# Scalar engine's hand-over from the expert loop to the final RMSNorm: the wait before the activation table is switched back

A Trainium2 kernel in raw Bass, reviewed for correctness before it was run.

## The reference

~~~python
import math
import jax
import jax.numpy as jnp
from jax import lax
import numpy as np
D_MODEL = 1024
BATCH = 1
SEQ = 1024
DEPTH = 1
DEC_BATCH = 1
DEC_SEQ = 32
PAST_LEN = 2048
CHUNK = 64
D_MIX = D_MODEL
D_MLSTM = D_MIX // 2
N_MLSTM_HEADS = 4
DH = D_MLSTM // N_MLSTM_HEADS
D_POOL = D_MIX - D_MLSTM
POOL_WINDOWS = (2, 4, 8, 16)
N_POOL_GROUPS = len(POOL_WINDOWS)
D_POOL_GROUP = D_POOL // N_POOL_GROUPS
POOL_STATE = max(POOL_WINDOWS) - 1
D_IN = 4 * D_MLSTM + 2 * N_MLSTM_HEADS + D_POOL
N_EXPERT_GROUPS = 4
EXPERTS_PER_GROUP = 4
N_EXPERTS = N_EXPERT_GROUPS * EXPERTS_PER_GROUP
TOP_K_INNER = 2
D_EXPERT = 512
EPS = 1e-6
M_INIT = -1e30
kernel_name = "hymba_mlstm_multipool_hiermoe_stream_step"
def rmsnorm(x, g):
    xf = x.astype(jnp.float32)
    r = lax.rsqrt(jnp.mean(xf * xf, axis=-1, keepdims=True) + EPS)
    return (xf * r).astype(x.dtype) * g
def mlstm_chunk_step(carry, inp):
    C, n, m = carry
    q, k, v, gi, lf = inp
    L = q.shape[2]
    b = jnp.cumsum(lf, axis=-1)
    causal = jnp.tril(jnp.ones((L, L), dtype=bool))
    log_d = jnp.where(causal, b[..., :, None] - b[..., None, :] + gi[..., None, :], -jnp.inf)
    log_inter = b + m[..., None]
    m_t = jnp.maximum(log_inter, jnp.max(log_d, axis=-1))
    d = jnp.exp(log_d - m_t[..., None])
    inter = jnp.exp(log_inter - m_t)
    s = jnp.einsum('bhtd,bhsd->bhts', q, k) * d
    num = inter[..., None] * jnp.einsum('bhtd,bhdv->bhtv', q, C) + jnp.einsum('bhts,bhsv->bhtv', s, v)
    den = inter * jnp.einsum('bhtd,bhd->bht', q, n) + jnp.sum(s, axis=-1)
    h = num / jnp.maximum(jnp.abs(den), jnp.exp(-m_t))[..., None]
    m_new = m_t[..., -1]
    w_s = jnp.exp(b[..., -1:] - b + gi - m_new[..., None])
    decay = jnp.exp(b[..., -1] + m - m_new)
    C_new = decay[..., None, None] * C + jnp.einsum('bhs,bhsd,bhsv->bhdv', w_s, k, v)
    n_new = decay[..., None] * n + jnp.einsum('bhs,bhsd->bhd', w_s, k)
    return (C_new, n_new, m_new), h
def mlstm_run(q, k, v, gi, lf, C, n, m):
    L = q.shape[2]
    if L <= CHUNK:
        (C, n, m), h = mlstm_chunk_step((C, n, m), (q, k, v, gi, lf))
        return h, C, n, m
    def to_chunks(a):
        a = a.reshape(a.shape[0], a.shape[1], L // CHUNK, CHUNK, *a.shape[3:])
        return jnp.moveaxis(a, 2, 0)
    (C, n, m), hs = lax.scan(mlstm_chunk_step, (C, n, m),
                             (to_chunks(q), to_chunks(k), to_chunks(v), to_chunks(gi), to_chunks(lf)))
    h = jnp.moveaxis(hs, 0, 2).reshape(q.shape)
    return h, C, n, m
def pool_mix(u, buf, pos0, pool_w, pool_scale):
    B, L, _ = u.shape
    full = jnp.concatenate([buf.astype(u.dtype), u], axis=1)
    uf = full.astype(jnp.float32)
    cs = jnp.concatenate([jnp.zeros((B, 1, D_POOL), jnp.float32), jnp.cumsum(uf, axis=1)], axis=1)
    pos = pos0 + jnp.arange(L)
    outs = []
    for g, w in enumerate(POOL_WINDOWS):
        sl = slice(g * D_POOL_GROUP, (g + 1) * D_POOL_GROUP)
        s = cs[:, POOL_STATE + 1:POOL_STATE + 1 + L, sl] - cs[:, POOL_STATE + 1 - w:POOL_STATE + 1 - w + L, sl]
        cnt = jnp.minimum(pos + 1, w).astype(jnp.float32)
        dlt = s / cnt[None, :, None] - uf[:, POOL_STATE:, sl]
        outs.append(jnp.einsum('bld,de->ble', dlt, pool_w[g].astype(jnp.float32)))
    out = jnp.concatenate(outs, axis=-1) * pool_scale.astype(jnp.float32)
    return out.astype(u.dtype), full[:, -POOL_STATE:, :]
def hier_moe(x, w_rg, b_rg, w_re, b_re, w_gate, w_up, w_down):
    B, L, _ = x.shape
    pg = jax.nn.softmax(jnp.einsum('bld,dg->blg', x, w_rg).astype(jnp.float32) + b_rg, axis=-1)
    pg_top, g_idx = lax.top_k(pg, 1)
    le = (jnp.einsum('bld,de->ble', x, w_re).astype(jnp.float32) + b_re).reshape(B, L, N_EXPERT_GROUPS, EXPERTS_PER_GROUP)
    le = jnp.take_along_axis(le, g_idx[..., None], axis=-2)[..., 0, :]
    pe = jax.nn.softmax(le, axis=-1)
    pv, pi = lax.top_k(pe, TOP_K_INNER)
    pv = pv / jnp.sum(pv, axis=-1, keepdims=True)
    inner = jnp.einsum('blk,blke->ble', pv, jax.nn.one_hot(pi, EXPERTS_PER_GROUP, dtype=jnp.float32))
    gates = (pg_top[..., None] * jax.nn.one_hot(g_idx[..., 0], N_EXPERT_GROUPS, dtype=jnp.float32)[..., None]
             * inner[..., None, :]).reshape(B, L, N_EXPERTS).astype(x.dtype)
    y = jnp.zeros_like(x)
    for e in range(N_EXPERTS):
        hid = jax.nn.silu(x @ w_gate[e]) * (x @ w_up[e])
        y = y + gates[..., e:e + 1] * (hid @ w_down[e])
    return y
def trunk_layer(x, C, n, m, buf, pos0, norm1_g, w_in, b_gates, mh_norm_g, pool_w, pool_scale, w_out,
                norm2_g, w_rg, b_rg, w_re, b_re, w_gate, w_up, w_down):
    B, L, _ = x.shape
    H = N_MLSTM_HEADS
    h = rmsnorm(x, norm1_g)
    p = h @ w_in
    def heads(a):
        return a.reshape(B, L, H, DH).transpose(0, 2, 1, 3).astype(jnp.float32)
    q = heads(p[..., 0:D_MLSTM])
    k = heads(p[..., D_MLSTM:2 * D_MLSTM]) * (DH ** -0.5)
    v = heads(p[..., 2 * D_MLSTM:3 * D_MLSTM])
    o = p[..., 3 * D_MLSTM:4 * D_MLSTM].astype(jnp.float32)
    bg = b_gates.astype(jnp.float32)
    gi = (p[..., 4 * D_MLSTM:4 * D_MLSTM + H].astype(jnp.float32) + bg[:H]).transpose(0, 2, 1)
    lf = jax.nn.log_sigmoid(p[..., 4 * D_MLSTM + H:4 * D_MLSTM + 2 * H].astype(jnp.float32) + bg[H:]).transpose(0, 2, 1)
    u = p[..., 4 * D_MLSTM + 2 * H:]
    hm, C, n, m = mlstm_run(q, k, v, gi, lf, C, n, m)
    hm = hm * lax.rsqrt(jnp.mean(hm * hm, axis=-1, keepdims=True) + EPS)
    hm = hm.transpose(0, 2, 1, 3).reshape(B, L, D_MLSTM) * mh_norm_g.astype(jnp.float32) * jax.nn.sigmoid(o)
    hp, buf = pool_mix(u, buf, pos0, pool_w, pool_scale)
    mix = jnp.concatenate([hm.astype(x.dtype), hp], axis=-1)
    x = x + mix @ w_out
    x = x + hier_moe(rmsnorm(x, norm2_g), w_rg, b_rg, w_re, b_re, w_gate, w_up, w_down)
    return x, C, n, m, buf
def setup_inputs(seed: int = 0) -> dict:
    key = jax.random.key(seed)
    ks = jax.random.split(key, 24)
    f32 = jnp.float32
    H = N_MLSTM_HEADS
    def nrm(k, shape, scale):
        return jax.random.normal(k, shape, f32) * scale
    b_gates = jnp.concatenate([nrm(ks[8], (DEPTH, H), 0.1),
                               jnp.linspace(3.0, 6.0, H, dtype=f32)[None, :] + nrm(ks[9], (DEPTH, H), 0.1)], axis=-1)
    return {
        'x_prompt': nrm(ks[0], (BATCH, SEQ, D_MODEL), 1.0),
        'x_sample': nrm(ks[1], (DEC_BATCH, DEC_SEQ, D_MODEL), 1.0),
        'state_mlstm_C': nrm(ks[2], (DEPTH, DEC_BATCH, H, DH, DH), 0.05),
        'state_mlstm_n': nrm(ks[3], (DEPTH, DEC_BATCH, H, DH), 0.05),
        'state_mlstm_m': nrm(ks[4], (DEPTH, DEC_BATCH, H), 1.0),
        'cache_pool': nrm(ks[5], (DEPTH, DEC_BATCH, POOL_STATE, D_POOL), 1.0),
        'norm1_g': 1.0 + nrm(ks[6], (DEPTH, D_MODEL), 0.02),
        'w_in': nrm(ks[7], (DEPTH, D_MODEL, D_IN), D_MODEL ** -0.5),
        'b_gates': b_gates,
        'mh_norm_g': 1.0 + nrm(ks[10], (DEPTH, D_MLSTM), 0.02),
        'pool_w': nrm(ks[11], (DEPTH, N_POOL_GROUPS, D_POOL_GROUP, D_POOL_GROUP), D_POOL_GROUP ** -0.5),
        'pool_scale': 1.0 + nrm(ks[12], (DEPTH, D_POOL), 0.1),
        'w_out': nrm(ks[13], (DEPTH, D_MIX, D_MODEL), D_MIX ** -0.5),
        'norm2_g': 1.0 + nrm(ks[14], (DEPTH, D_MODEL), 0.02),
        'w_router_group': nrm(ks[15], (DEPTH, D_MODEL, N_EXPERT_GROUPS), D_MODEL ** -0.5),
        'b_router_group': nrm(ks[16], (DEPTH, N_EXPERT_GROUPS), 0.01),
        'w_router_expert': nrm(ks[17], (DEPTH, D_MODEL, N_EXPERTS), D_MODEL ** -0.5),
        'b_router_expert': nrm(ks[18], (DEPTH, N_EXPERTS), 0.01),
        'w_gate': nrm(ks[19], (DEPTH, N_EXPERTS, D_MODEL, D_EXPERT), D_MODEL ** -0.5),
        'w_up': nrm(ks[20], (DEPTH, N_EXPERTS, D_MODEL, D_EXPERT), D_MODEL ** -0.5),
        'w_down': nrm(ks[21], (DEPTH, N_EXPERTS, D_EXPERT, D_MODEL), D_EXPERT ** -0.5),
        'norm_f_g': 1.0 + nrm(ks[22], (D_MODEL,), 0.02),
    }
def reference(x_prompt, x_sample, state_mlstm_C, state_mlstm_n, state_mlstm_m, cache_pool,
              norm1_g, w_in, b_gates, mh_norm_g, pool_w, pool_scale, w_out, norm2_g,
              w_router_group, b_router_group, w_router_expert, b_router_expert,
              w_gate, w_up, w_down, norm_f_g):
    B = x_prompt.shape[0]
    H = N_MLSTM_HEADS
    xp, xs = x_prompt, x_sample
    Cp_l, np_l, mp_l, bp_l = [], [], [], []
    Cs_l, ns_l, ms_l, bs_l = [], [], [], []
    for l in range(DEPTH):
        lw = (norm1_g[l], w_in[l], b_gates[l], mh_norm_g[l], pool_w[l], pool_scale[l], w_out[l], norm2_g[l],
              w_router_group[l], b_router_group[l], w_router_expert[l], b_router_expert[l],
              w_gate[l], w_up[l], w_down[l])
        C0 = jnp.zeros((B, H, DH, DH), jnp.float32)
        n0 = jnp.zeros((B, H, DH), jnp.float32)
        m0 = jnp.full((B, H), M_INIT, jnp.float32)
        buf0 = jnp.zeros((B, POOL_STATE, D_POOL), xp.dtype)
        xp, Cp, np_, mp, bp = trunk_layer(xp, C0, n0, m0, buf0, 0, *lw)
        xs, Cs, ns, ms, bs = trunk_layer(xs, state_mlstm_C[l].astype(jnp.float32), state_mlstm_n[l].astype(jnp.float32),
                                         state_mlstm_m[l].astype(jnp.float32), cache_pool[l], PAST_LEN, *lw)
        Cp_l.append(Cp); np_l.append(np_); mp_l.append(mp); bp_l.append(bp)
        Cs_l.append(Cs); ns_l.append(ns); ms_l.append(ms); bs_l.append(bs)
    y_prompt = rmsnorm(xp, norm_f_g)
    y_sample = rmsnorm(xs, norm_f_g)
    return (y_prompt, y_sample,
            jnp.stack(Cp_l), jnp.stack(np_l), jnp.stack(mp_l), jnp.stack(bp_l),
            jnp.stack(Cs_l), jnp.stack(ns_l), jnp.stack(ms_l), jnp.stack(bs_l))
_drawn_inputs = setup_inputs
def setup_inputs(seed=0):
    import zlib
    import numpy as np
    out = dict(_drawn_inputs(seed))
    spreads = {}
    factors = {'mh_norm_g': 3.517,
     'b_router_group': 5.02,
     'b_router_expert': 25.015,
     'norm_f_g': 8.017,
     'norm2_g': 3.296}
    for name, (base, spread) in spreads.items():
        noise = np.random.default_rng([zlib.crc32(name.encode()), seed]).standard_normal(out[name].shape)
        drawn = base * np.exp(spread * noise) if base else spread * noise
        out[name] = jnp.asarray(drawn.astype(out[name].dtype))
    for name, factor in factors.items():
        out[name] = (out[name] * factor).astype(out[name].dtype)
    return out
~~~

## The kernel before

This version passed the check below.

Parts that the change does not touch are left out, as marked.

~~~python
import concourse.bass as bass
from concourse import mybir
from contextlib import ExitStack
def hymba_step(nc, x_prompt, x_sample, state_C, state_n, state_m, cache_pool, norm1_g, w_in, b_gates,
               mh_norm_g, pool_w, pool_scale, w_out, norm2_g, w_rg, b_rg, w_re, b_re,
               w_gate, w_up, w_down, norm_f_g,
               y_prompt, y_sample, C_prompt, n_prompt, m_prompt, pool_prompt,
               C_sample, n_sample, m_sample, pool_sample):
    F32, I32, U32 = mybir.dt.float32, mybir.dt.int32, mybir.dt.uint32
    ALU, ACT, AX = mybir.AluOpType, mybir.ActivationFunctionType, mybir.AxisListType
    P = 128
    D = x_prompt.shape[2]
    SEQ, DEC = x_prompt.shape[1], x_sample.shape[1]
    H, DH = state_C.shape[2], state_C.shape[3]
    DM = H * DH
    NG, GW = pool_w.shape[1], pool_w.shape[2]
    HIST = cache_pool.shape[2]
    DIN = w_in.shape[2]
    NE, FE = w_gate.shape[1], w_gate.shape[3]
    EG = w_rg.shape[2]
    EPG = NE // EG
    EPS = 1e-6
    M_INIT = -1e30
    KD = D // P
    KF = FE // P
    NT = SEQ // P + 1
    LAST = NT - 1
    DECP = 1
    TILE = [0, NT - 1] + list(range(1, NT - 1))
    ROWS = [DEC if t == DECP else P for t in range(NT)]
    START = [TILE[t] * P for t in range(NT)]
    PAIR = P + DEC
    TOK = SEQ + DEC
    V1 = DH + 1
    Q0, K0, V0, O0, G0, U0 = 0, DM, 2 * DM, 3 * DM, 4 * DM, 4 * DM + 2 * H
    NP, RP, NQ = 5, 30, 4
    BLOCK = NP * RP
    PIECE = D // NQ
    MAXB = -(-TOK // BLOCK)
    CAP = MAXB * BLOCK
    NB = NE + (2 * TOK - NE) // BLOCK
    TABLE = -(-(NE * CAP + 32 * NP) // P) * P
    NR = EG + NE
    YB = ((5, 0, 3), (6, 3, 6), (7, 6, 8))
    GB = (2, 3, 4, 0)
    KH, FH = KD // 2, KF // 2
    ids_d = nc.dram_tensor("ids_d", [TABLE, 1], I32).ap()
    h2_d = nc.dram_tensor("h2_d", [TOK, D], F32).ap()
    x1_d = nc.dram_tensor("x1_d", [TOK, D], F32).ap()
    YROWS = -(-NB * BLOCK // P) * P
    ye_d = nc.dram_tensor("ye_d", [YROWS, D], F32).ap()
    ctx = ExitStack()
    with ctx:
        def sb(name, shape, dt=F32):
            return ctx.enter_context(nc.sbuf_tensor(name, shape, dt))
        def sem(name):
            return ctx.enter_context(nc.semaphore(name))
# ... lines 58 to 120 left out
        HM = sb("HM", [P, P])
# ... lines 122 to 150 left out
        RING = 5
# ... lines 152 to 155 left out
        GROUPS = (range(0, 3), range(3, 6), range(6, NT))
        xa = [xn[:, :], xn2[:, :]] + [m[:, :, :].rearrange("p k t -> p (k t)")[:, 0:D] for m in (hT, h2T, mixT)]
        xa += [xbuf[:, t % 4, :] for t in range(NT - 4, NT)]
        B = [ctx.enter_context(nc.psum_tensor(f"bank{i}", [P, 512], F32)) for i in range(8)]
# ... lines 160 to 175 left out
        S = {n: sem(n) for n in names}
# ... lines 177 to 180 left out
        w_loaded = [sem(f"w_loaded{c}") for c in range(6)]
        ids_in, y_stored, carried = sem("ids_in"), sem("y_stored"), sem("carried")
        xt_raw, gx_ready = sem("xt_raw"), sem("gx_ready")
        gu_half, gu_done = sem("gu_half"), sem("gu_done")
        silu_ready, hid_ready, d0_used = sem("silu_ready"), sem("hid_ready"), sem("d0_used")
        dn_done, y_ready = sem("dn_done"), sem("y_ready")
        mixed_a, mixed, fs0, yo_ready, back = sem("mixed_a"), sem("mixed"), sem("fs0"), sem("yo_ready"), sem("back")
        def hT_of(t, k):
            return hT[:, k, P:PAIR] if t == DECP else hT[:, k, 0:P]
# ... lines 190 to 194 left out
        PAIRED = ((4, 0), (6, 1), (2, 5))
# ... lines 196 to 206 left out
        OG = (DM + 2 * H) // 2
# ... lines 208 to 212 left out
        SMALL, LATE = 6, 8
        @block.sync
        def _(sp):
# ... lines 216 to 259 left out
            FILL = 4
            for t in range(NT):
                R = ROWS[t]
# ... lines 263 to 298 left out
            after(sp, "table_ready", 1)
            nblocks = sp.value_load(tabi[0:1, 2 * (NB + 1):2 * (NB + 1) + 1], min_val=1, max_val=NB)
            with sp.Fori(2, nblocks + 1) as j:
                e = sp.value_load(tabi[0:1, bass.ds(j - 1, 1)], min_val=0, max_val=NE - 1)
                for half in range(2):
# ... lines 304 to 308 left out
            def store_y(t):
                R = ROWS[t]
# ... lines 311 to 318 left out
        def _(pool):
# ... lines 320 to 341 left out
            link(g.memset(ulast[:, 0], 0.0))
            for q in range(NQ):
                link(g.memset(qcol[32 * q:32 * q + 32, :], q))
            link(g.iota(ioi[:, :], pattern=[[1, 64]], base=0, channel_multiplier=0))
            g.iota(tokid[:, :], pattern=[[NQ * P, NT]], base=0, channel_multiplier=NQ).then_inc(S["consts"], 1)
            def carry_wait():
                g.tensor_tensor(pad[:, 1:2], pad[:, 0:1], pad[:, 0:1], ALU.mult).then_inc(carried, 1)
            def pool_mean(t):
                R = ROWS[t]
# ... lines 351 to 374 left out
            def causal(t):
                R = ROWS[t]
# ... lines 377 to 379 left out
            def scatter(t):
                R = ROWS[t]
# ... lines 382 to 390 left out
            for i in range(NT + 2):
# ... lines 392 to 395 left out
                if 2 <= i:
                    scatter(i - 2)
            h2_q = h2_d.rearrange("t (q d) -> (t q) d", q=NQ)
            def gather_tokens():
                for c in range(NP):
# ... lines 401 to 403 left out
            def load_ids(row):
                src = ids_d[bass.ds(row, 32 * NP), :].rearrange("(i a) o -> i (a o)", a=NP)
                pool.dma_start(idraw, src.unsqueeze(0).broadcast_to([NQ, 32, NP])).then_inc(ids_in, 16)
            def add_quarter():
                g.tensor_tensor(idt, idraw, qcol[:, :].broadcast_to([P, NP]), ALU.add).then_inc(carried, 1)
# ... lines 409 to 414 left out
            gather_tokens()
            after(pool, "table_ready", 1)
            nblocks = pool.value_load(tabi[0:1, 2 * (NB + 1):2 * (NB + 1) + 1], min_val=1, max_val=NB)
            with pool.Fori(2, nblocks + 1) as j:
                row = pool.value_load(tabi[0:1, bass.ds(j + NB, 1)], min_val=0, max_val=NE * CAP)
                load_ids(row)
                pool.wait_ge(ids_in, 16 * j)
                pool.wait_ge(gx_ready, j - 1)
                add_quarter()
                pool.wait_ge(carried, 2 * j - 2)
                carry_wait()
                gather_tokens()
            def gather_rows(n, t, dst, done):
                R = ROWS[t]
                g.indirect_dma_start(out=dst[0:R, :], out_offset=None, in_=ye_d,
                                     in_offset=bass.IndirectOffsetOnAxis(
                                         ap=yslot[0:R, n, t:t + 1].bitcast(U32), axis=0)).then_inc(done, 16)
            pool.wait_ge(y_stored, 16 * NQ * nblocks)
            pool.sem_inc(carried, 1)
            pool.wait_ge(gathered, 16 * NP * nblocks)
            pool.wait_ge(carried, 2 * nblocks)
            carry_wait()
            after(pool, "yslot_ready", 1)
            for t in range(NT):
                if t >= RING:
                    pool.wait_ge(mixed_a, t - RING + 1)
                gather_rows(0, t, ya[t % RING], a_rows[t % RING])
            pool.wait_ge(y_stored, 16 * NQ * nblocks + 16 * NQ)
            pool.wait_ge(carried, 2 * nblocks + 1)
            carry_wait()
            for t in range(NT):
                gather_rows(1, t, yb[t], b_rows[t])
        @block.scalar
        def _(act):
            step = [0]
            def link(ins):
                step[0] += 1
                ins.then_inc(S["act_step"], 1)
                act.wait_ge(S["act_step"], step[0])
            a = nc.scalar
            def rsqrt_start(src, rows, c, n, scale, done):
                link(a.activation(sm[0:rows, c:c + n], src, ACT.Ln, bias=epst[0:rows, :], scale=scale))
                a.activation(sm[0:rows, c + n:c + 2 * n], sm[0:rows, c:c + n], ACT.Exp, scale=-0.5).then_inc(S[done], 1)
            def norm_in(t):
                R = ROWS[t]
                act.wait_ge(x_in[t % 4], 16 * (t // 4 + 1))
                after(act, "xn_ready", t)
                after(act, "xT_done", t)
                link(a.activation(xn[0:R, :], xbuf[0:R, t % 4, :], ACT.Square, accum_out=sm[0:R, 0:1]))
                rsqrt_start(sm[0:R, 0:1], R, 1, 1, 1.0 / D, "rs0")
            def v_o(t):
                R, b = ROWS[t], t % 2
                after(act, "v_done", t + 1)
                a.activation(vaug[0:R, b, :, 0:DH], bank(turn_a(t), R, H, DH), ACT.Copy).then_inc(S["v_ready"], 1)
                after(act, "o_done", t + 1)
                if t >= 2:
                    after(act, "hm_ready", t - 1)
                a.activation(sig[0:R, b, 0:OG], B[turn_b(t)][0:R, 0:OG], ACT.Exp, scale=-1.0)
                a.activation(sig[0:R, b, OG:DM], B[turn_g(t)][0:R, 0:DM - OG], ACT.Exp, scale=-1.0
                             ).then_inc(S["eo_ready"], 1)
            def decay_matrix(t):
                R = ROWS[t]
                after(act, "abc_done", t + 1)
                after(act, "hmt_ready", t + 1)
                after(act, "num_done", t)
                for h in range(H):
                    last = a.activation(dexp[0:R, h, 0:R], bank(4, R, H, R)[:, h], ACT.Exp, bias=hmt[0:R, h:h + 1])
                last.then_inc(S["d_ready"], 1)
            def route_exps(t):
                R = ROWS[t]
                after(act, "rexp_in", t + 1)
                a.activation(rt[0:R, 24:28], rt[0:R, 20:24], ACT.Exp, accum_out=rt[0:R, 28:29])
                a.activation(rt[0:R, 30:31], rt[0:R, 29:30], ACT.Exp).then_inc(S["rexp"], 1)
            def q_k_pair():
                for which, (dst, name, scale) in enumerate(((qT, "q", 1.0), (kT, "k", DH ** -0.5))):
                    after(act, name + "_done", 2)
                    for t in (0, DECP):
                        R, b = ROWS[t], t % 2
                        a.activation(dst[:, b, 0:3, 0:R], pair_of(which, t, 0), ACT.Copy, scale=scale)
                        a.activation(dst[:, b, 3:4, 0:R], pair_of(which, t, 1), ACT.Copy, scale=scale
                                     ).then_inc(S[name + "_ready"], 1)
            def u_pair():
                after(act, "u_done", 2)
                for t in (0, DECP):
                    R, b = ROWS[t], t % 2
                    a.activation(ubuf[:, b, 0:3, HIST:HIST + R], pair_of(2, t, 0), ACT.Copy)
                    a.activation(ubuf[:, b, 3:4, HIST:HIST + R], pair_of(2, t, 1), ACT.Copy).then_inc(S["u_ready"], 1)
            def q_k(t):
                R, b = ROWS[t], t % 2
                after(act, "q_done", t + 1)
                a.activation(qT[:, b, :, 0:R], bank(turn_a(t), P, H, R), ACT.Copy).then_inc(S["q_ready"], 1)
                after(act, "k_done", t + 1)
                a.activation(kT[:, b, :, 0:R], bank(turn_b(t), P, H, R), ACT.Copy, scale=DH ** -0.5).then_inc(S["k_ready"], 1)
            def gates_u(t):
                R, b = ROWS[t], t % 2
                after(act, "gz_ready", t + 1)
                a.activation(sm[0:R, 60:64], sm[0:R, 56:60], ACT.Exp, scale=-1.0).then_inc(S["gexp"], 1)
                after(act, "gu1", t + 1)
                a.activation(sm[0:R, 68:72], sm[0:R, 64:68], ACT.Ln).then_inc(S["gln"], 1)
                if t == 0:
                    u_pair()
                if t <= DECP:
                    return
                after(act, "u_done", t + 1)
                after(act, "dlt_ready", t)
                a.activation(ubuf[:, b, :, HIST:HIST + R], bank(turn_a(t), P, NG, R), ACT.Copy).then_inc(S["u_ready"], 1)
            def head_norm(t):
                R = ROWS[t]
                after(act, "hv_ready", t + 1)
                for h in range(H):
                    link(a.activation(nsb[0:R, h, 0:DH], isb[0:R, h, 0:DH], ACT.Square, accum_out=sm[0:R, 16 + h:17 + h]))
                rsqrt_start(sm[0:R, 16:20], R, 20, H, 1.0 / DH, "hs0")
            def head_exps(t):
                R = ROWS[t]
                mprev = m_before(t)
                after(act, "scan_ready", t + 1)
                a.activation(HM[32:32 + H, 0:R], A4[:, 0:R], ACT.Exp, bias=mprev)
                a.activation(HM[64:64 + H, 0:R], mrun[:, t % 2, 0:R], ACT.Exp, scale=-1.0)
                a.activation(HM[96:96 + H, 0:R], HM[0:H, 0:R], ACT.Exp, bias=A4[:, R - 1:R])
                a.activation(dec1[:, :], A4[:, R - 1:R], ACT.Exp, bias=mprev).then_inc(S["hexp"], 1)
            def mix_a(t):
                R = ROWS[t]
                after(act, "hmt2_done", t + 1)
                a.activation(mixT[:, 0:H, 0:R], bank(4, P, H, R), ACT.Copy).then_inc(S["mixa_ready"], 1)
            def norm_2(t):
                R = ROWS[t]
                after(act, "x1_ready", 2 * t + 2)
                after(act, "xn2_ready", t)
                after(act, "h2_stored", 16 * t)
                after(act, "h2T_done", t)
                link(a.activation(xn2[0:R, :], xbuf[0:R, t % 4, :], ACT.Square, accum_out=sm[0:R, 8:9]))
                rsqrt_start(sm[0:R, 8:9], R, 9, 1, 1.0 / D, "rs20")
            act.dma_start(g1[:, :], norm1_g[0, :].rearrange("(k p) -> p k", p=P), allow_slow_non_contiguous=True).then_inc(S["g1_in"], 16)
            act.preload_act_table_set("natural_log_exp_and_others")
            after(act, "dve_step", 1)
            norm_in(0)
            after(act, "consts", 1)
            for i in range(NT + 2):
                if i == NT:
                    decay_matrix(LAST)
                    head_norm(LAST)
                    mix_a(LAST)
                    route_exps(LAST - 1)
                    norm_2(LAST)
                    continue
                if i + 1 < NT:
                    norm_in(i + 1)
                if i < NT:
                    v_o(i)
                if 1 <= i <= NT:
                    decay_matrix(i - 1)
                if 2 <= i:
                    route_exps(i - 2)
                if i == 0:
                    q_k_pair()
                if DECP < i < NT:
                    q_k(i)
                if i < NT:
                    gates_u(i)
                if 1 <= i <= NT:
                    head_norm(i - 1)
                    mix_a(i - 1)
                if i < NT:
                    head_exps(i)
                if 1 <= i <= NT:
                    norm_2(i - 1)
            after(act, "table_ready", 1)
            after(act, "ye_zeroed", 16 * 4)
            nblocks = act.value_load(tabi[0:1, 2 * (NB + 1):2 * (NB + 1) + 1], min_val=0, max_val=NB)
            for signal, credit in ((silu_ready, 4), (y_stored, 16 * NQ)):
                act.sem_inc(signal, credit)
            with act.Fori(1, nblocks + 1) as j:
                for f in range(KF):
                    act.wait_ge(gu_done, 4 * j + (f + 1))
                    act.wait_ge(hid_ready, 4 * j + max(f - 1, 0))
                    a.activation(sgl[:, f % 2, :], B[GB[f]][:, 0:BLOCK], ACT.Silu).then_inc(silu_ready, 1)
                act.wait_ge(y_ready, 3 * j + 3)
                rows = ye_d[bass.ds(j * BLOCK - BLOCK, BLOCK), :].rearrange("(i a) d -> i a d", a=NP)
                for q in range(NQ):
                    act.dma_start(rows[:, :, q * PIECE:(q + 1) * PIECE], yrow[32 * q:32 * q + RP, :, :]).then_inc(y_stored, 16)
            act.wait_ge(y_stored, 16 * NQ * nblocks + 16 * NQ)
            act.preload_act_table_set("natural_log_exp_and_others")
            for group in GROUPS:
                c0, c1 = group[0], group[-1] + 1
                for t in group:
                    R = ROWS[t]
                    act.wait_ge(mixed, t + 1)
                    link(a.activation(scrap[0:R, :], xa[t][0:R, :], ACT.Square, accum_out=fs[0:R, 0, t:t + 1]))
                link(a.activation(fs[:, 1, c0:c1], fs[:, 0, c0:c1], ACT.Ln, bias=epst[:, :], scale=1.0 / D))
                a.activation(fs[:, 2, c0:c1], fs[:, 1, c0:c1], ACT.Exp, scale=-0.5).then_inc(fs0, 1)
        @block.vector
        def _(dve):
            step = [0]
            def link(ins):
                step[0] += 1
                ins.then_inc(S["dve_step"], 1)
                dve.wait_ge(S["dve_step"], step[0])
            v = nc.vector
            def wide(x, shape):
                return x.unsqueeze(2).broadcast_to(shape)
            def newton(rows, ss, y0, c, n, scale):
                t1, t2 = sm[0:rows, c:c + n], sm[0:rows, c + n:c + 2 * n]
                link(v.tensor_scalar(t1, ss, scale, EPS, ALU.mult, ALU.add))
                link(v.tensor_tensor(t2, y0, y0, ALU.mult))
                link(v.tensor_tensor(t2, t2, t1, ALU.mult))
                link(v.tensor_scalar(t2, t2, -0.5, 1.5, ALU.mult, ALU.add))
                link(v.tensor_tensor(t1, t2, y0, ALU.mult))
                return t1
            def norm_x(t):
                R = ROWS[t]
                after(dve, "rs0", t + 1)
                r = newton(R, sm[0:R, 0:1], sm[0:R, 2:3], 3, 1, 1.0 / D)
                after(dve, "xT_done", t)
                v.tensor_scalar(xn[0:R, :], xbuf[0:R, t % 4, :], r, None, ALU.mult).then_inc(S["xn_ready"], 1)
            def h_evac(t):
                R = ROWS[t]
                after(dve, "xT_done", t + 1)
                if t != DECP:
                    after(dve, "u_done", t)
                c = P if t == DECP else 0
                for n in range(2):
                    last = v.tensor_tensor(hT[:, 4 * n:4 * n + 4, c:c + R], bank(n, P, 4, R),
                                           wide(g1[:, 4 * n:4 * n + 4], [P, 4, R]), ALU.mult)
                last.then_inc(S["hT_ready"], 1)
            def h2_evac(t):
                R = ROWS[t]
                after(dve, "h2T_done", t + 1)
                after(dve, "lo_done", t)
                for n in range(2):
                    last = v.tensor_tensor(h2T[:, 4 * n:4 * n + 4, 0:R], bank(h2_bank(t, n), P, 4, R),
                                           wide(g2[:, 4 * n:4 * n + 4], [P, 4, R]), ALU.mult)
                last.then_inc(S["h2T_ready"], 1)
            def sigmoid_o(t):
                R, b = ROWS[t], t % 2
                after(dve, "eo_ready", t + 1)
                link(v.tensor_scalar(sig[0:R, b, :], sig[0:R, b, :], 1.0, None, ALU.add))
                link(v.reciprocal(sig[0:R, b, :], sig[0:R, b, :]))
                link(v.tensor_tensor(sig[0:R, b, :], sig[0:R, b, :], mhg[0:R, :], ALU.mult))
            def mix_start(t):
                R = ROWS[t]
                after(dve, "hmT_done", t + 1)
                after(dve, "d_ready", t)
                v.tensor_copy(hmt[0:R, :], B[7][0:R, 0:P]).then_inc(S["hmt_ready"], 1)
                after(dve, "dec_done", t + 1)
                v.tensor_copy(dcy[:, :], B[0][:, 0:H]).then_inc(S["dcy_ready"], 1)
                after(dve, "kt_done", t + 1)
                dve.wait_ge(S["hmt_ready"], t + 1)
                v.tensor_tensor(kw[0:R, :, :], bank(6, R, H, DH), wide(hmt[0:R, 96:96 + H], [R, H, DH]),
                                ALU.mult).then_inc(S["kw_ready"], 1)
                after(dve, "st_done", t + 1)
                after(dve, "d_ready", t + 1)
                v.tensor_tensor(dexp[0:R, :, 0:R], bank(5, R, H, R), dexp[0:R, :, 0:R], ALU.mult).then_inc(S["p_ready"], 1)
            def logits(t):
                R = ROWS[t]
                after(dve, "lo_done", t + 1)
                v.tensor_tensor(rt[0:R, 0:NR], B[7][0:R, 0:NR], brt[0:R, :], ALU.add).then_inc(S["lo_read"], 1)
                dve.wait_ge(S["lo_read"], t + 1)
            def first_max(R, src, mx, onehot, tmp):
                link(v.tensor_reduce(out=mx, in_=src, axis=AX.X, op=ALU.max))
                link(v.tensor_tensor(tmp, src, mx.broadcast_to([R, 4]), ALU.is_equal))
                link(v.scalar_tensor_tensor(out=tmp, in0=tmp, scalar=-8.0, in1=iof[0:R, 0:4], op0=ALU.mult, op1=ALU.add))
                link(v.tensor_reduce(out=rt[0:R, 159:160], in_=tmp, axis=AX.X, op=ALU.min))
                link(v.tensor_tensor(onehot, tmp, rt[0:R, 159:160].broadcast_to([R, 4]), ALU.is_equal))
            def routing(t):
                R = ROWS[t]
                r = rt[0:R]
                lg, lgs = rt[0:R, 0:EG], rt[0:R, 20:24]
                goh, oh1, oh2, tmp = rt[0:R, 32:36], rt[0:R, 36:40], rt[0:R, 40:44], rt[0:R, 44:48]
                les, les2 = rt[0:R, 48:52], rt[0:R, 52:56]
                mg, m1, m2 = rt[0:R, 56:57], rt[0:R, 57:58], rt[0:R, 58:59]
                cube = rt[0:R, 64:64 + NE]
                first_max(R, lg, mg, goh, tmp)
                link(v.tensor_tensor(lgs, lg, mg.broadcast_to([R, EG]), ALU.subtract))
                link(v.tensor_tensor(cube.rearrange("p (e g) -> p e g", e=EPG),
                                     rt[0:R, EG:NR].rearrange("p (g e) -> p e g", e=EPG),
                                     goh.unsqueeze(1).broadcast_to([R, EPG, EG]), ALU.mult))
                link(v.tensor_reduce(out=les, in_=cube.rearrange("p (e g) -> p e g", e=EPG), axis=AX.X, op=ALU.add))
                first_max(R, les, m1, oh1, tmp)
                link(v.scalar_tensor_tensor(out=les2, in0=oh1, scalar=M_INIT, in1=les, op0=ALU.mult, op1=ALU.add))
                first_max(R, les2, m2, oh2, tmp)
                v.tensor_tensor(rt[0:R, 29:30], m2, m1, ALU.subtract).then_inc(S["rexp_in"], 1)
                for n, o in enumerate((oh1, oh2)):
                    link(v.tensor_tensor(oh[0:R, t, n, :].rearrange("p (g e) -> p g e", e=EPG),
                                         wide(goh, [R, EG, EPG]), o.unsqueeze(1).broadcast_to([R, EG, EPG]), ALU.mult))
                v.tensor_tensor(oh[0:R, t, 2, :], oh[0:R, t, 0, :], oh[0:R, t, 1, :], ALU.add).then_inc(S["route_ready"], 1)
                after(dve, "rexp", t + 1)
                link(v.scalar_tensor_tensor(out=rt[0:R, 60:61], in0=rt[0:R, 30:31], scalar=1.0, in1=rt[0:R, 28:29],
                                            op0=ALU.add, op1=ALU.mult))
                link(v.reciprocal(gates[0:R, 0, t:t + 1], rt[0:R, 60:61]))
                link(v.tensor_tensor(gates[0:R, 1, t:t + 1], gates[0:R, 0, t:t + 1], rt[0:R, 30:31], ALU.mult))
            def places(t):
                R = ROWS[t]
                after(dve, "rank_done", t + 1)
                place = rt[0:R, 80:96]
                link(v.tensor_tensor(place, B[7][0:R, 0:NE], cnt[0:R, :], ALU.add))
                link(v.tensor_tensor(place, place, ecap[0:R, :], ALU.add))
                v.tensor_tensor(cnt[:, :], B[7][:, NE:2 * NE], cnt[:, :], ALU.add).then_inc(S["rank_read"], 1)
                for n in range(2):
                    link(v.tensor_tensor(rt[0:R, 96 + 16 * n:112 + 16 * n], oh[0:R, t, n, :], place, ALU.mult))
                    link(v.tensor_reduce(out=slotf[0:R, n, t:t + 1], in_=rt[0:R, 96 + 16 * n:112 + 16 * n], axis=AX.X, op=ALU.add))
                v.tensor_copy(slots[0:R, :, t:t + 1], slotf[0:R, :, t:t + 1]).then_inc(S["slot_ready"], 1)
            def numerators(t):
                R = ROWS[t]
                after(dve, "upd_done", t + 1)
                after(dve, "hmt2_done", t)
                inter = hmt[0:R, 32:32 + H]
                h3 = B[6][0:R, 0:3 * V1].rearrange("p (a b) -> p a b", a=3)
                link(v.tensor_tensor(isb[0:R, 0:3, :], bank(4, R, 3, V1), wide(inter[:, 0:3], [R, 3, V1]), ALU.mult))
                link(v.tensor_tensor(isb[0:R, 3:4, :], h3[:, 0:1], wide(inter[:, 3:4], [R, 1, V1]), ALU.mult))
                v.tensor_tensor(nsb[0:R, 0:3, :], bank(5, R, 3, V1), isb[0:R, 0:3, :], ALU.add)
                v.tensor_tensor(nsb[0:R, 3:4, :], h3[:, 1:2], isb[0:R, 3:4, :], ALU.add).then_inc(S["nsb_ready"], 1)
                st = Cs if t == DECP else Cp
                for h in range(H):
                    src = B[6][:, 2 * V1:3 * V1] if h == 3 else bank(1, P, 3, V1)[:, h]
                    last = v.scalar_tensor_tensor(out=st[:, h, :], in0=st[:, h, :], scalar=dcy[:, h:h + 1], in1=src,
                                                  op0=ALU.mult, op1=ALU.add)
                last.then_inc(S["state_ready"], 1)
            def gate_logs(t):
                R = ROWS[t]
                gz, az, e, u, lnu = (sm[0:R, c:c + n] for c, n in ((48, 8), (56, 4), (60, 4), (64, 4), (68, 4)))
                nd, ru = sm[0:R, 72:76], sm[0:R, 76:80]
                z = gz[:, H:2 * H]
                v.scalar_tensor_tensor(out=az, in0=z, scalar=-1.0, in1=z, op0=ALU.mult, op1=ALU.max).then_inc(S["gz_ready"], 1)
                after(dve, "gT_done", t)
                link(v.tensor_copy(glg[0:R, 0:H], gz[:, 0:H]))
                after(dve, "gexp", t + 1)
                v.tensor_scalar(u, e, 1.0, None, ALU.add).then_inc(S["gu1"], 1)
                dve.wait_ge(S["gu1"], t + 1)
                link(v.scalar_tensor_tensor(out=nd, in0=u, scalar=1.0, in1=e, op0=ALU.subtract, op1=ALU.subtract))
                link(v.reciprocal(ru, u))
                link(v.tensor_tensor(nd, nd, ru, ALU.mult))
                after(dve, "gln", t + 1)
                link(v.tensor_tensor(nd, lnu, nd, ALU.subtract))
                v.scalar_tensor_tensor(out=glg[0:R, H:2 * H], in0=z, scalar=0.0, in1=nd, op0=ALU.min,
                                       op1=ALU.subtract).then_inc(S["gl_ready"], 1)
            def gate_read(t):
                R = ROWS[t]
                after(dve, "eo_ready", t + 1)
                v.tensor_tensor(sm[0:R, 48:56], B[turn_g(t)][0:R, DM - OG:OG], bgt[0:R, :], ALU.add).then_inc(S["g_read"], 1)
                dve.wait_ge(S["g_read"], t + 1)
            def head_out(t):
                R, b = ROWS[t], t % 2
                den = sm[0:R, 88:92]
                dve.wait_ge(S["nsb_ready"], t + 1)
                raw = nsb[0:R, :, DH:V1]
                link(v.scalar_tensor_tensor(out=den.unsqueeze(2), in0=raw, scalar=-1.0, in1=raw, op0=ALU.mult, op1=ALU.max))
                link(v.tensor_tensor(den, den, hmt[0:R, 64:64 + H], ALU.max))
                link(v.reciprocal(den, den))
                v.tensor_tensor(isb[0:R, :, 0:DH], nsb[0:R, :, 0:DH], wide(den, [R, H, DH]), ALU.mult).then_inc(S["hv_ready"], 1)
                after(dve, "hs0", t + 1)
                r = newton(R, sm[0:R, 16:20], sm[0:R, 24:28], 28, H, 1.0 / DH)
                link(v.tensor_tensor(isb[0:R, :, 0:DH], isb[0:R, :, 0:DH], wide(r, [R, H, DH]), ALU.mult))
                v.tensor_tensor(isb[0:R, :, 0:DH], isb[0:R, :, 0:DH], sig[0:R, b, :].rearrange("p (h d) -> p h d", h=H),
                                ALU.mult).then_inc(S["hm_ready"], 1)
            def scans(t):
                R, b = ROWS[t], t % 2
                mprev = m_before(t)
                after(dve, "gT_done", t + 1)
                v.tensor_copy(gt[:, :, 0:R], B[7][0:H, 0:2 * P].rearrange("p (a b) -> p a b", a=2)[:, :, 0:R]
                              ).then_inc(S["gT_read"], 1)
                dve.wait_ge(S["gT_read"], t + 1)
# ... lines 776 to 786 left out
            def mix_b(t):
                R = ROWS[t]
# ... lines 789 to 792 left out
            def residual(t):
                R = ROWS[t]
# ... lines 795 to 798 left out
            def norm_x1(t):
                R = ROWS[t]
# ... lines 801 to 875 left out
            NJ = NB + 1
# ... lines 877 to 909 left out
            def y_window(b, n):
                at = B[b][:, 0:n * BLOCK]
                return bass.AP(at.tensor, at.offset, [list(at.ap[0]), [BLOCK, n], [RP, NP], [1, 32]])
            nblocks = dve.value_load(tabi[0:1, 2 * NJ:2 * NJ + 1], min_val=0, max_val=NB)
            for signal, credit in ((hid_ready, 4), (y_ready, 3)):
                dve.sem_inc(signal, credit)
# ... lines 916 to 935 left out
            def results(j):
                dve.wait_ge(y_stored, 16 * NQ * j)
                for n, (b, m0, m1) in enumerate(YB):
                    dve.wait_ge(dn_done, 3 * j + (n + 1))
                    v.transpose(yrow[:, :, 32 * m0:32 * m1].rearrange("p a (m i) -> p m a i", i=32),
                                y_window(b, m1 - m0)).then_inc(y_ready, 1)
            with dve.Fori(1, nblocks) as j:
                products(j)
                dve.wait_ge(gu_done, 4 * j + 4)
                gather_turn(j + 1)
                results(j)
            def combine(n, src, t, done):
                R = ROWS[t]
                for q in range(NQ):
                    xq = xa[t][0:R, :].rearrange("p (m q i) -> p m q i", m=KD, q=NQ)[:, :, q, :]
                    yq = src[0:R, q * PIECE:(q + 1) * PIECE].rearrange("p (m i) -> p m i", m=KD)
                    last = v.scalar_tensor_tensor(out=xq, in0=yq, scalar=gateo[0:R, n, t:t + 1], in1=xq,
# ... lines 953 to 957 left out
            def later(t):
                dve.wait_ge(b_rows[t], 16)
                dve.wait_ge(mixed_a, t + 1)
                combine(1, yb[t], t, mixed)
            def outputs(n):
                group = GROUPS[n]
# ... lines 964 to 971 left out
                for t in group:
                    R = ROWS[t]
                    dve.wait_ge(mixed, t + 1)
                    v.scalar_tensor_tensor(out=yb[t][0:R, :], in0=xa[t][0:R, :], scalar=fs[0:R, 3, t:t + 1], in1=nfg[0:R, :],
                                           op0=ALU.mult, op1=ALU.mult).then_inc(yo_ready, 1)
            products(nblocks)
            dve.wait_ge(back, 16 * (NT - 3))
            for t in range(RING):
                sooner(t)
            results(nblocks)
            for t in range(RING, NT):
                sooner(t)
# ... lines 984 to 991 left out
        def _(pe):
# ... lines 993 to 999 left out
            def x_transposes(t):
                R = ROWS[t]
# ... lines 1002 to 1008 left out
            def h2_transposes(t):
                R = ROWS[t]
# ... lines 1011 to 1019 left out
            def rows_by(b, t, c, w, name):
                R = ROWS[t]
# ... lines 1022 to 1024 left out
            def o_and_gates(t):
                R = ROWS[t]
# ... lines 1027 to 1035 left out
            def cols_by(b, t, c, name, part=range(4)):
                R = ROWS[t]
# ... lines 1038 to 1104 left out
            def gate_transposes(t):
                R = ROWS[t]
# ... lines 1107 to 1112 left out
            def pool_mix(t):
                R = ROWS[t]
# ... lines 1115 to 1119 left out
            def out_of_pool(t, i):
                R = ROWS[t]
# ... lines 1122 to 1135 left out
            def head_transposes(t):
                R = ROWS[t]
# ... lines 1138 to 1142 left out
            def out_of_heads(t):
                R = ROWS[t]
# ... lines 1145 to 1149 left out
            def router(t):
                R = ROWS[t]
# ... lines 1152 to 1158 left out
            def ranks(t):
                R = ROWS[t]
# ... lines 1161 to 1254 left out
            after(pe, "table_ready", 1)
            nblocks = pe.value_load(tabi[0:1, 2 * (NB + 1):2 * (NB + 1) + 1], min_val=0, max_val=NB)
            with pe.Fori(1, nblocks + 1) as j:
                pe.wait_ge(gx_ready, j)
                for half in range(2):
# ... lines 1260 to 1284 left out
_INS = ['x_prompt', 'x_sample', 'state_mlstm_C', 'state_mlstm_n', 'state_mlstm_m', 'cache_pool', 'norm1_g', 'w_in',
        'b_gates', 'mh_norm_g', 'pool_w', 'pool_scale', 'w_out', 'norm2_g', 'w_router_group', 'b_router_group',
        'w_router_expert', 'b_router_expert', 'w_gate', 'w_up', 'w_down', 'norm_f_g']
def kernel(**inputs):
# ... lines 1289 to 1294 left out
    for name in _INS:
        a = _np.ascontiguousarray(inputs[name])
        arrays[f"in_{name}"] = a
        args.append(nc.dram_tensor(f"in_{name}", a.shape, _mybir.dt.from_np(a.dtype), kind="ExternalInput").ap())
# ... lines 1299 to 1304 left out
    for i, shape in enumerate(shapes):
        args.append(nc.dram_tensor(f"out_{i}", shape, _mybir.dt.float32, kind="ExternalOutput").ap())
# ... lines 1307 to 1310 left out
~~~

## The change

After the expert loop the Scalar engine leaves the Silu table and loads the exp/log set for the final norm. This version ties that switch to the residual rows being complete: it goes through the token tiles and waits on `mixed`, which the Vector engine raises as it adds the second expert's rows. It replaces the wait for the last expert-row stores, since combined rows already imply that those stores have landed. The group-by-group Square, Ln and Exp work then follows as before.

~~~diff
--- before.py
+++ after.py
@@ -591,9 +591,11 @@
                 act.wait_ge(y_ready, 3 * j + 3)
                 rows = ye_d[bass.ds(j * BLOCK - BLOCK, BLOCK), :].rearrange("(i a) d -> i a d", a=NP)
                 for q in range(NQ):
                     act.dma_start(rows[:, :, q * PIECE:(q + 1) * PIECE], yrow[32 * q:32 * q + RP, :, :]).then_inc(y_stored, 16)
-            act.wait_ge(y_stored, 16 * NQ * nblocks + 16 * NQ)
+            for t in range(NT):
+                R = ROWS[t]
+                act.wait_ge(mixed, 2 * (t + 1))
             act.preload_act_table_set("natural_log_exp_and_others")
             for group in GROUPS:
                 c0, c1 = group[0], group[-1] + 1
                 for t in group:
~~~

## The check

The check is the build for the chip, then a run in the instruction-level simulator with its race detector on. The run must end, and the outputs must be finite and agree with the reference within bounds. The ways it can end:

A. it passes
B. a data race: two accesses to the same memory (SBUF, PSUM or DRAM) that nothing orders, a PSUM bank conflict among them
C. a semaphore race: a wait that different increments can meet, or an increment or clear that is not ordered with a wait and can change what the wait sees
D. deadlock or hang: instructions wait on each other for ever, whether the build finds the cycle, the simulator stops, or the run times out
E. NaN or inf turns up in an output or on the way
F. wrong values: finite, but they differ from the reference by more than the check allows
G. a read of memory that was never written or still holds another tile's data, or an access out of bounds
H. the build refuses the kernel: no space, an operand or instruction that the hardware rules do not allow, or a check of the builder such as low-precision accumulation
I. the chip stops the program with an error

## The review, before the run

The change touches one point in the Scalar stream. The wait for all stores, `act.wait_ge(y_stored, 16 * NQ * nblocks + 16 * NQ)`, is gone. A loop over `range(NT)` with `act.wait_ge(mixed, 2 * (t + 1))` stands in its place.

**Counts on `mixed` (least trusted place).**
- `NT = SEQ // P + 1` is 1024/128 + 1 = 9.
- The only visible producer is `later(t)`, which calls `combine(1, yb[t], t, mixed)`. `sooner` must feed `mixed_a`, since `later(t)` waits on `mixed_a, t + 1` and the Pool on `mixed_a, t - RING + 1`.
- The tail of `combine` is left out. It issues NQ = 4 operations and keeps `last`, the form used throughout for one increment per call.
- The consumers agree on one increment per tile. The Scalar group loop and `outputs` both use `wait_ge(mixed, t + 1)`, and tile 8 needs 9. Two per tile would let those waits pass early, and the earlier version passed the race detector.
- So `mixed` ends at 9. The new waits ask for 2, 4, 6, 8, 10, 12, 14, 16, 18. At t = 4 the wait needs 10, which never comes.
- No credit is added to `mixed`. The `sem_inc` credits visible go to `silu_ready`, `y_stored`, `hid_ready`, `y_ready` and `carried`.

**The circle with the Vector engine.** `fs0` is raised by the Scalar engine after each group's Square, Ln and Exp, all of which now stand behind the new loop. `outputs(n)` scales by `fs[0:R, 3, t:t + 1]`, which is derived from the Exp result that `fs0` announces. If the Vector stream emits `outputs(0)` before the last `later(t)`, it stops there with `mixed` below 9 while the Scalar engine waits for more. If all nine `later` calls come first, the Scalar engine still stops at 10. Even at two increments per tile, an interleaved order would block, because the whole of `mixed` is demanded before the first `fs0`. `yo_ready` never rises, so the final output stores stay unissued.

**The removed wait.** Its loss alone looks safe. `mixed` follows `b_rows`. Those gathers follow the Pool's `pool.wait_ge(y_stored, 16 * NQ * nblocks + 16 * NQ)`. A correct wait on `mixed` therefore covers the stores out of `yrow`. The table switch follows the last Silu in the same queue.

**Expert loop counts.**
- `y_stored` gets a credit of 64 and 64 per block, so it ends at 64·nblocks + 64, which is what the Pool asks for. `results(j)` waits for 64·j, which is met by the credit and j − 1 blocks.
- `y_ready` gets a credit of 3 and three per block, so `3 * j + 3` is met on every trip.
- `silu_ready` and `hid_ready` carry credits of 4 and are unchanged.
- The Scalar engine therefore leaves the loop as before, and the nine gathers of each kind can run.

**Races and values.** No buffer, bank, shape or dtype changes, and `R = ROWS[t]` in the new loop is unused. The Scalar engine writes `scrap` and `fs` only after the new waits, so nothing new is reached early. Numerics and uninitialised reads are unaffected before the stop. The builder has no shape or space reason to refuse a wait on an existing semaphore.

The failure expected is a run that stops with the Scalar engine on `mixed`, the Vector engine on `fs0` and the final output stores behind them.

Chances: A 2%, B 1%, C 1%, D 94%, E 0.5%, F 0.5%, G 0.5%, H 0.5%, I 0%.

Forecast: D

## The result

The version deadlocked.

~~~text
DeadlockException: Deadlock detected!
simulate(): machine quiescent with 10 timeline(s) still parked — deadlock:
  core 0 I-1415: parked on SemWait { wait: SyncWait { sync_type: semaphore, id: 231, ant_name: Some("mixed"), wait_mode: sem_ge_imm, wait_value: Some(6), wait_reg: None }, receive_overhead_ns: 4 }
  core 0 I-217: parked on SemWait { wait: SyncWait { sync_type: semaphore, id: 233, ant_name: Some("yo_ready"), wait_mode: sem_ge_imm, wait_value: Some(1), wait_reg: None }, receive_overhead_ns: 0 }
  core 0 I-3532: parked on SemWait { wait: SyncWait { sync_type: semaphore, id: 232, ant_name: Some("fs0"), wait_mode: sem_ge_imm, wait_value: Some(1), wait_reg: None }, receive_overhead_ns: 7 }
  core 0 I-3534: parked on DeviceAcquire { device: Engine { engine: DVE, component: WAIT_STAGE }, role: OTHER, parts: DeviceParts { mask: 65535, mode: 0 } }
  core 0 I-3536: parked on DeviceAcquire { device: Engine { engine: DVE, component: WAIT_STAGE }, role: OTHER, parts: DeviceParts { mask: 65535, mode: 0 } }
  core 0 I-3538: parked on DeviceAcquire { device: Engine { engine: DVE, component: WAIT_STAGE }, role: OTHER, parts: DeviceParts { mask: 65535, mode: 0 } }
  core 0 I-3540: parked on DeviceAcquire { device: Engine { engine: DVE, component: WAIT_STAGE }, role: OTHER, parts: DeviceParts { mask: 65535, mode: 0 } }
  core 0 I-3542: parked on DeviceAcquire { device: Engine { engine: DVE, component: WAIT_STAGE }, role: OTHER, parts: DeviceParts { mask: 65535, mode: 0 } }
  core 0 I-5990: parked on SemWait { wait: SyncWait { sync_type: semaphore, id: 97, ant_name: Some("barrier_Pool_Activation_PE_DVE_SP_release"), wait_mode: sem_ge_imm, wait_value: Some(1), wait_reg: None }, receive_overhead_ns: 12 }
  core 0 I-5996: parked on SemWait { wait: SyncWait { sync_type: semaphore, id: 96, ant_name: Some("barrier_Pool_Activation_PE_DVE_SP_gather"), wait_mode: sem_ge_imm, wait_value: Some(4), wait_reg: None }, receive_overhead_ns: 8 }
  Core 0: DVE waits for ACT, ACT waits for DVE.
  The program has branches, so an instruction said to be still to come may never run.
  Core 0: DVE is stuck at I-3532 (TensorScalarPtr, kernel.py:969): fs0 (Sem232) is 0 and must be >= 1. ACT I-1430 (Activation, kernel.py:606) would add 1, but comes 10 instructions after I-1415, where ACT is stuck; 2 more instructions would add to it.
  Core 0: ACT is stuck at I-1415 (EventSemaphore, just before kernel.py:598): mixed (Sem231) is 4 and must be >= 6. DVE I-3553 (TensorScalarPtr, kernel.py:954) would add 1, but comes 13 instructions after I-3532, where DVE is stuck; 4 more instructions would add to it.
[cut]
~~~

## The repair

A later version passed the same check. Against the failing version:

~~~diff
--- before.py
+++ after.py
@@ -586,21 +586,18 @@
             with act.Fori(1, nblocks + 1) as j:
                 for f in range(KF):
                     act.wait_ge(gu_done, 4 * j + (f + 1))
                     act.wait_ge(hid_ready, 4 * j + max(f - 1, 0))
                     a.activation(sgl[:, f % 2, :], B[GB[f]][:, 0:BLOCK], ACT.Silu).then_inc(silu_ready, 1)
                 act.wait_ge(y_ready, 3 * j + 3)
                 rows = ye_d[bass.ds(j * BLOCK - BLOCK, BLOCK), :].rearrange("(i a) d -> i a d", a=NP)
                 for q in range(NQ):
                     act.dma_start(rows[:, :, q * PIECE:(q + 1) * PIECE], yrow[32 * q:32 * q + RP, :, :]).then_inc(y_stored, 16)
-            for t in range(NT):
-                R = ROWS[t]
-                act.wait_ge(mixed, 2 * (t + 1))
             act.preload_act_table_set("natural_log_exp_and_others")
             for group in GROUPS:
                 c0, c1 = group[0], group[-1] + 1
                 for t in group:
                     R = ROWS[t]
                     act.wait_ge(mixed, t + 1)
                     link(a.activation(scrap[0:R, :], xa[t][0:R, :], ACT.Square, accum_out=fs[0:R, 0, t:t + 1]))
                 link(a.activation(fs[:, 1, c0:c1], fs[:, 0, c0:c1], ACT.Ln, bias=epst[:, :], scale=1.0 / D))
                 a.activation(fs[:, 2, c0:c1], fs[:, 1, c0:c1], ACT.Exp, scale=-0.5).then_inc(fs0, 1)
~~~

## Why

**The lines at fault.** The added loop sits before the final norm on the Scalar engine:
`for t in range(NT):` … `act.wait_ge(mixed, 2 * (t + 1))`.
With NT = 9 it asks for 2, 4, 6, 8, 10, 12, 14, 16 and 18, all before the first increment of `fs0`.

**What `mixed` can reach.** The tool reads `mixed` as 4, says I-3553 at kernel.py:954 would add 1, and says 4 more instructions would add to it. That makes 4 + 1 + 4 = 9, one per tile. Line 954 is the `v.scalar_tensor_tensor` in `combine`, which `later(t)` calls with `mixed`. The wait for 10 at t = 4 could therefore never be met in any order.

**Code order.**
- On the Vector engine, I-3532 (kernel.py:969, needs `fs0` >= 1) comes first. I-3553, the next increment of `mixed`, comes 13 instructions later.
- On the Scalar engine, I-1415 (just before kernel.py:598, needs `mixed` >= 6) comes first. I-1430 (kernel.py:606, the Exp that raises `fs0`) comes 10 instructions later.

**How the message comes about.**
1. The Vector engine raises `mixed` to 4 and stops at I-3532, because `fs0` is 0.
2. The Scalar engine passes the waits for 2 (t = 0) and 4 (t = 1). It stops at the third, which needs 6 (t = 2).
3. The next increment of `mixed` stands behind the Vector engine's wait. The first increment of `fs0` stands behind the Scalar engine's wait. Neither can move.

The other parked entries follow. Five instructions are parked on the Vector engine's wait stage, I-217 waits for `yo_ready`, which `outputs` raises later, and two wait on barrier semaphores.

**Two defects in one loop.** The factor 2 makes the last five waits impossible. The placement is wrong on its own: with `t + 1` in place of `2 * (t + 1)`, the wait for 5 would still block, because the Vector engine holds at 4 until `fs0` rises (not run). Correcting the factor alone would not cure it.

**The repair.** It deletes the three added lines and nothing else. The existing `act.wait_ge(mixed, t + 1)` in the group loop then orders each Square after its row. Group 0 holds tiles 0 to 2 and needs only 3, which is within the 4 already raised. `fs0` rises, the Vector engine goes on, and the later groups need 6 and 9, which is all that is produced. This cures the fault, because the ring is cut and each row's Square still waits for that row.

The repair does not bring back `act.wait_ge(y_stored, 16 * NQ * nblocks + 16 * NQ)`, and the version passes. The check therefore does not need that wait. The Pool still has the same wait before `gather_rows(1, t, yb[t], b_rows[t])`. `R = ROWS[t]` in the deleted loop had no effect.

**Not settled.** The lines that order `later` and `outputs` on the Vector engine are left out, so the tool message alone shows that `fs0` is awaited after 4 increments. The message is cut at the end. Nothing shows what the `y_stored` wait was worth in time.

## On a chip

The same program would hang on a chip: each engine runs its own stream and blocks on a semaphore, and the two waits here hold each other whatever the timing. This rests on the counts in the code and the tool message, and on the Trainium skill's "Debugging Trainium Hangs", which names an unsatisfiable set of semaphore waits as a cause of kernel hangs. No chip run is shown.

## The review in hindsight

The review was right, and the deciding step was to count the producers of `mixed` against the new thresholds: one increment per `later(t)`, nine in all, against waits up to 18. The tool's 4 + 1 + 4 confirms the nine.

Its second step, the circle through `fs0`, turned out to be the one that stopped the run. It wrote that if `outputs(0)` comes before the last `later(t)`, the Vector engine "stops there with `mixed` below 9". That is what happened, with `mixed` at 4 and the Scalar engine at the wait for 6. The stop at 10 that it put first was never reached. The order that decides between the two is in lines left out.

Its remark that losing the `y_stored` wait "looks safe" is borne out by the repaired version, which also lacks that wait and passes.

## What to carry to other kernels

When a wait is added or moved, first total all the increments its semaphore ever gets and compare that total with the largest threshold over every trip. Then look at what the waiting engine signals after that wait. If the producer needs one of those signals before it has raised the semaphore far enough, the two engines block each other even when the total is sufficient. Waiting for a whole set ahead of a loop that works group by group is the form to check, because the producer may be interleaved with that loop.
